# A change to a kernel

A Trainium2 kernel in raw Bass. Each change is traced through the code before it is run; then its result is given, and at the end why.

## The inputs

From the reference program:

~~~python
D_MODEL = 1024
BATCH = 1
SEQ = 256
DEPTH = 1
GRID_W = 64
SSM_HEADS = 16
SSM_HEAD_DIM = 64
SSM_INNER = SSM_HEADS * SSM_HEAD_DIM
SSM_GROUPS = 2
SSM_STATE = 128
SSM_CONV = 5
SSM_CHUNK = 128
CONV_CH = SSM_INNER + 2 * SSM_GROUPS * SSM_STATE
ATTN_HEADS = 8
ATTN_KV_HEADS = 2
ATTN_HEAD_DIM = 128
ATTN_Q_WIDTH = ATTN_HEADS * ATTN_HEAD_DIM
ATTN_KV_WIDTH = ATTN_KV_HEADS * ATTN_HEAD_DIM
ATTN_Q_BLOCK = 128
ROPE_THETA = 10000.0
ROPE_AXIS_DIM = ATTN_HEAD_DIM // 2
N_BRANCHES = 2
Z_END = SSM_INNER
XBC_END = Z_END + CONV_CH
DTF_END = XBC_END + SSM_HEADS
DTB_END = DTF_END + SSM_HEADS
Q_END = DTB_END + ATTN_Q_WIDTH
K_END = Q_END + ATTN_KV_WIDTH
V_END = K_END + ATTN_KV_WIDTH
IN_COLS = V_END + N_BRANCHES * D_MODEL
SPLITS = [Z_END, XBC_END, DTF_END, DTB_END, Q_END, K_END, V_END]
N_EXPERTS = 32
TOP_K = 4
D_EXPERT = D_MODEL
SWIGLU_LIMIT = 7.0
SWIGLU_ALPHA = 1.702
MOE_BLOCK = 128
NORM_EPS = 1e-6
kernel_name = "hybrid_ssd_axial_gqa_moe_encoder"
~~~

The reference program's inputs, by name, type and shape:

~~~text
x: float32 [1, 256, 1024]
g_mix: float32 [1, 1024]
w_in: float32 [1, 1024, 6176]
conv_w: float32 [1, 5, 1536]
conv_b: float32 [1, 1536]
dt_bias_f: float32 [1, 16]
dt_bias_b: float32 [1, 16]
a_log_f: float32 [1, 16]
a_log_b: float32 [1, 16]
d_skip: float32 [1, 16]
g_ssm: float32 [1, 1024]
q_norm_g: float32 [1, 128]
k_norm_g: float32 [1, 128]
w_br_ssm: float32 [1, 1024, 1024]
w_br_attn: float32 [1, 1024, 1024]
w_out: float32 [1, 1024, 1024]
g_ffn: float32 [1, 1024]
w_router: float32 [1, 1024, 32]
b_router: float32 [1, 32]
w_mlp1: float32 [1, 32, 1024, 2048]
b_mlp1: float32 [1, 32, 2048]
w_mlp2: float32 [1, 32, 1024, 1024]
b_mlp2: float32 [1, 32, 1024]
g_final: float32 [1024]
~~~

## The kernel

This version passes the check below. Parts that the changes do not touch are left out, as marked.

~~~python
import math
import concourse.bass as bass
from concourse import mybir
from contextlib import ExitStack
F32 = mybir.dt.float32
I32 = mybir.dt.int32
ALU = mybir.AluOpType
ACT = mybir.ActivationFunctionType
AXX = mybir.AxisListType.X
P = 128
D = 1024
SEQ = 256
TT = SEQ // P
KD = D // P
NH = 16
HD = 64
NST = 128
CONV = 5
PAD = (CONV - 1) // 2
XBC_TILES = (D + 2 * 2 * NST) // P
AH = 8
KVH = 2
AD = 128
XBC0 = D
DT0 = XBC0 + XBC_TILES * P
Q0 = DT0 + 2 * NH
G0 = Q0 + AH * AD + 2 * KVH * AD
NE = 32
TOPK = 4
DE = D
LIMIT = 7.0
WARM = 4
ALPHA = 1.702
EPS = 1e-6
CAP = 64
NPASS = SEQ // CAP
NEG = -1e30
NO_LOGIT = -3e38
PICKED = -2e38
UW = 256
UNIT = KD * UW
RING_MIX = 10
SUMS = 4
RING = 16
PAIRS = RING // 2
PAIR_ORDER = (7, 3, 4, 0, 6, 5, 1, 2)
EXP_UNITS = 12
EXP_PAIRS = EXP_UNITS // 2
SPLIT_PAIRS = (KD // 2 - 1, EXP_PAIRS - 1)
HALVED = (PAIRS, PAIRS + 1)
BODY = 4
AWAY_PAIRS = (13, 15)
RING_PAIRS = tuple(g for g in range(BODY * EXP_PAIRS) if g not in AWAY_PAIRS)
BF16 = mybir.dt.bfloat16
U_XBC, U_Z, U_K, U_Q, U_V, U_G, U_BA, U_BS, U_O = 0, 6, 10, 11, 15, 16, 24, 28, 32
N_MIX = 36
R_GMIX, R_GSSM, R_GFFN, R_CB, R_CW = 0, 8, 16, 24, 36
N_ROWS = R_CW + CONV * XBC_TILES
C_ID, C_ONE, C_LE = (P * i for i in range(3))
C_FIRST = 2 * P
C_IOTA = 3 * P
C_GE, C_NEGF, C_ZERO, C_NEGB = (C_IOTA + CAP + P * i for i in range(4))
C_COS = C_NEGB + P
C_SIN = C_COS + TT * AD
N_CONST = C_SIN + TT * AD
SLAB = 212000
def shape_constants():
    import numpy as np
    r = np.arange(P)
    c = np.zeros((P, N_CONST), np.float32)
    c[:, C_ID:C_ID + P] = r[:, None] == r[None, :]
    c[:, C_LE:C_LE + P] = r[:, None] <= r[None, :]
    c[:, C_GE:C_GE + P] = r[:, None] >= r[None, :]
    c[:, C_ONE:C_ONE + P] = 1.0
    c[:, C_NEGF:C_NEGF + P] = np.where(r[:, None] > r[None, :], NEG, 0.0)
    c[:, C_NEGB:C_NEGB + P] = np.where(r[:, None] < r[None, :], NEG, 0.0)
    c[:, C_IOTA:C_IOTA + CAP] = np.arange(1, CAP + 1)[None, :]
    half = AD // 4
    inv = np.float32(10000.0) ** (-np.arange(0, AD // 2, 2, dtype=np.float32) / np.float32(AD // 2))
    tok = np.arange(SEQ)
    for axis, pos in enumerate((tok // 64, tok % 64)):
        ang = (pos.astype(np.float32)[:, None] * inv).astype(np.float32)
        cos, sin = np.cos(ang).astype(np.float32), np.sin(ang).astype(np.float32)
        for t in range(TT):
            for h, sign in ((0, -1.0), (1, 1.0)):
                o = t * AD + axis * 2 * half + h * half
                c[:, C_COS + o:C_COS + o + half] = cos[t * P:(t + 1) * P]
                c[:, C_SIN + o:C_SIN + o + half] = sign * sin[t * P:(t + 1) * P]
    return c
def encoder_layer(nc, x, g_mix, w_in, conv_w, conv_b, dt_bias_f, dt_bias_b, a_log_f, a_log_b, d_skip,
                  g_ssm, q_norm_g, k_norm_g, w_br_ssm, w_br_attn, w_out, g_ffn, w_router, b_router,
                  w_mlp1, b_mlp1, w_mlp2, b_mlp2, g_final, consts, out):
    with ExitStack() as ctx:
        base = -(-nc.sbuf_base // 32) * 32
        ctx.enter_context(nc.sbuf_tensor("slab", [P, (SLAB + 32) // 4], F32))
        top = [base]
        place_of = {}
        def sb(name, shape, dt=F32, at=None):
            size = int(math.prod(shape[1:])) * mybir.dt.size(dt)
            off = top[0] if at is None else at
            place_of[name] = off
            if at is None:
                top[0] += -(-size // 32) * 32
                assert top[0] <= base + SLAB
            return nc.alloc_sbuf_tensor_at(name, shape, dt, offset=off)
        def sem(name):
            return ctx.enter_context(nc.semaphore(name))
        acs_d = nc.dram_tensor("acs_rows", [32, SEQ], F32, kind="Internal").ap()
        bank = [ctx.enter_context(nc.psum_tensor(f"bank{i}", [P, 512], F32)) for i in range(8)]
        ring = sb("ring", [P, RING, UNIT])
        over = sb("over", [P, (RING - RING_MIX) * UNIT], at=place_of["ring"] + RING_MIX * UNIT * 4)
        sig = over[:, 0:4096].rearrange("p (m l) -> p m l", m=16)
        roped = over[:, 0:2560].rearrange("p (t n) -> p t n", t=TT)
        xbcT = over[:, 4096:7168].rearrange("p (m l) -> p m l", m=XBC_TILES)
        siluz = over[:, 7168:9216].rearrange("p (m l) -> p m l", m=KD)
        b1raw = over[0:NE, 7168:9216]
        b1v = b1raw.rearrange("e (b a p i) -> e b a i p", b=2, a=2, i=4)
        qk = over[:, 9216:11776].rearrange("p (t n) -> p t n", t=TT)
        kT = over[:, 11776:12288].rearrange("p (h l) -> p h l", h=KVH)
        xres = sb("xres", [P, TT, D])
        hN = sb("hN", [P, TT, D])
        hT = sb("hT", [P, KD, SEQ])
        cst = sb("cst", [P, N_CONST])
        wdt = sb("wdt", [P, KD, 2 * NH])
        dtv = sb("dtv", [P, TT, 32])
        dta = sb("dta", [P, TT, 32])
        dtu = sb("dtu", [P, TT, 32])
        acsN = sb("acsN", [P, TT, 32])
        nacs = sb("nacs", [P, TT, 32])
        acsT = sb("acsT", [32, SEQ])
        prm = sb("prm", [P, P])
        dske = sb("dske", [8, P])
        sel = sb("sel", [P, 32])
        mix_only = sb("mix_only", [P, UNIT], at=place_of["cst"] + 4 * C_GE)
        assert place_of["mix_only"] + 4 * UNIT <= top[0]
        prmT = sb("prmT", [P, N_ROWS + 8])
        dskr = sb("dskr", [8, 2])
        b1T = sb("b1T", [P, NE, 16])
        wr = sb("wr", [P, KD, NE])
        vec = sb("vec", [P, 2 * NH + 2 * NH + NE + 2 * AD])
        dtb_b, alog_b, brt_b = vec[:, 0:32], vec[:, 32:64], vec[:, 64:96]
        kg_b, qg_b = vec[:, 96:224], vec[:, 224:352]
        stat = sb("stat", [P, 64])
        arena = sb("arena", [P, 10000])
        vN = arena[:, 0:512].rearrange("p (t n) -> p t n", t=TT)
        qT = arena[:, 512:2560].rearrange("p (h l) -> p h l", h=AH)
        cb = arena[:, 2560:3584].rearrange("p (g i l) -> p g i l", g=2, i=TT)
        ebuf = arena[:, 3584:5120].rearrange("p (h l) -> p h l", h=2)
        gbuf = arena[:, 5120:7168].rearrange("p (b h i l) -> p b h i l", b=2, h=2, i=TT)
        prob = arena[:, 7168:7680].rearrange("p (t s) -> p t s", t=TT)
        probT = arena[:, 7680:8192].rearrange("p (i q) -> p i q", i=TT)
        ropeb = arena[:, 3584:4096].rearrange("p (t n) -> p t n", t=TT)
        dtp = arena[:, 7168:7424]
        seg_even = arena[:, 8192:9216]
        seg_first = over[:, 2560:3584]
        seg_odd = over[:, 9216:10240]
        xp = arena[:, 8192:9232].rearrange("p (b m l) -> p b m l", b=2, m=2)
        sqacc = arena[:, 9232:9488]
        sqb = arena[:, 9488:9744]
        rB = arena[:, 9744:10000]
        gfr = arena[0:4, 0:256].rearrange("a (p j) -> a j p", j=2)
        slotW = arena[:, 0:512].rearrange("p (b t s) -> p b t s", b=2, t=TT)
        x32 = arena[:, 512:1024].rearrange("p (k s) -> p k s", k=KD)
        ga = arena[:, 1024:1536]
        ub = arena[:, 1536:2048]
        act32 = ub.rearrange("p (k s) -> p k s", k=KD)
        wT = arena[0:NE, 9536:9792]
        gfin = arena[:, 2048:3072]
        b2s = arena[0:NE, 2048:3072]
        grow = arena[NE:NE + 1, 2048:3072]
        sg = arena[:, 3072:3584]
        wide = arena[:, 3584:5632]
        hb3 = sb("hb3", [P, TT, D], BF16, at=place_of["arena"] + 4 * 3584)
        hs = arena[:, 4608:5632]
        ysb = arena[:, 5632:6144]
        slotWT = arena[:, 6656:6912]
        lastWT = arena[:, 9536:9792]
        AWAY = {26: mix_only[:, :], 27: hN[:, :, :].rearrange("p t d -> p (t d)"),
                30: hT[:, :, :].rearrange("p k l -> p (k l)"), 31: xres[:, :, :].rearrange("p t d -> p (t d)")}
        lg36 = arena[:, 6912:6984].rearrange("p (t e) -> p t e", t=TT)
        lgt = lg36[:, :, 0:NE]
        left36 = arena[:, 6984:7056].rearrange("p (t e) -> p t e", t=TT)
        top8 = arena[:, 7056:7072].rearrange("p (t e) -> p t e", t=TT)
        expl = arena[:, 7072:7136].rearrange("p (t e) -> p t e", t=TT)
        shifted = arena[:, 7136:7138]
        x1T = hN[:, :, :].rearrange("p t d -> p (t d)").rearrange("p (k l) -> p k l", k=KD)
        slot0 = slotW[:, 1, :, 0:CAP]
        m_leb = sb("m_leb", [P, P], BF16, at=place_of["arena"] + 4 * 9360)
        onesb = sb("onesb", [P, P], BF16, at=place_of["arena"] + 4 * 9424)
        msk = sb("msk", [P, TT, NE], BF16, at=place_of["arena"] + 4 * 9488)
        ssq = sb("ssq", [P, TT, 4], at=place_of["arena"] + 4 * 9520)
        hb1 = sb("hb1", [P, TT, D], BF16, at=place_of["arena"] + 4 * 7184)
        hb2 = sb("hb2", [P, TT, D], BF16, at=place_of["arena"] + 4 * (7184 + 1024))
        hb = (hb1, hb2, hb3)
        slotP = sb("slotP", [P, 2, TT, CAP], BF16, at=place_of["arena"] + 4 * (7184 + 2048))
        rankm = sb("rankm", [P, TT, NE])
        wtok = sb("wtok", [P, TT, NE])
        cnt = sb("cnt", [P, 2])
        over_i = sb("over_i", [P, 1], I32)
        ident = cst[:, C_ID:C_ID + P]
        m_le = cst[:, C_LE:C_LE + P]
        m_ge = cst[:, C_GE:C_GE + P]
        ones = cst[:, C_ONE:C_ONE + P]
        iota = cst[:, C_IOTA:C_IOTA + CAP]
        slot_full = [sem(f"slot_full{i}") for i in range(RING_MIX)]
        pair_full = [sem(f"pair_full{i}") for i in range(PAIRS)]
        half_full = [sem(f"half_full{h}") for h in range(2)]
        away_full = sem("away_full")
        unit_done = sem("unit_done")
        c_in = sem("c_in"); warm_ready = sem("warm_ready"); first_in = sem("first_in"); x_in = [sem(f"x_in{t}") for t in range(TT)]; row_in = sem("row_in"); b1_in = sem("b1_in")
        vec_in = sem("vec_in"); dsk_in = sem("dsk_in"); wdt_in = sem("wdt_in"); late_in = sem("late_in")
        gfin_ready = sem("gfin_ready"); gain_psum = sem("gain_psum"); rows_done = sem("rows_done"); out_done = sem("out_done")
        act_step = sem("act_step"); dve_step = sem("dve_step"); pool_step = sem("pool_step")
        moe_dve_step = sem("moe_dve_step")
        dsk_ready = sem("dsk_ready"); prm_ready = sem("prm_ready"); prm_taken = sem("prm_taken")
        xsq_ready = sem("xsq_ready"); xr_ready = sem("xr_ready"); xT_psum = sem("xT_psum"); xT_low = sem("xT_low"); xT_high = sem("xT_high"); xrB_psum = sem("xrB_psum")
        xg_ready = sem("xg_ready")
        hT_ready = sem("hT_ready")
        unit_taken = sem("unit_taken")
        conv_done = sem("conv_done"); silu_done = sem("silu_done")
        dt_psum = sem("dt_psum"); dt_in = sem("dt_in"); dt_exp = sem("dt_exp"); a_ready = sem("a_ready")
        acs_psum = sem("acs_psum"); acsN_ready = sem("acsN_ready"); sel_ready = sem("sel_ready"); acsT_psum = sem("acsT_psum")
        acsT_ready = sem("acsT_ready"); dtp_psum = sem("dtp_psum"); dtp_ready = sem("dtp_ready")
        acs_stored = sem("acs_stored"); seg_in = [sem(f"seg_in{b}") for b in range(2)]
        xN_psum = sem("xN_psum"); xN_ready = sem("xN_ready"); cb_psum = sem("cb_psum"); cb_ready = sem("cb_ready")
        qsq_ready = sem("qsq_ready"); qr_ready = sem("qr_ready"); roped_ready = sem("roped_ready")
        qT_psum = sem("qT_psum"); qT_ready = sem("qT_ready")
        seg_masked = sem("seg_masked"); seg_exp = sem("seg_exp"); g_ready = sem("g_ready")
        sc_psum = sem("sc_psum"); sc_max = sem("sc_max"); sc_exp = sem("sc_exp"); prob_ready = sem("prob_ready")
        probT_psum = sem("probT_psum"); probT_ready = sem("probT_ready")
        o_psum = sem("o_psum"); o_ready = sem("o_ready")
        y_psum = sem("y_psum"); yz_ready = sem("yz_ready"); ysq_ready = sem("ysq_ready"); ysq_added = sem("ysq_added")
        yg_ready = sem("yg_ready")
        yr_ready = sem("yr_ready"); diag_ready = sem("diag_ready"); rB_psum = sem("rB_psum")
        ssq_psum = sem("ssq_psum"); ssq_ready = sem("ssq_ready"); rB_ready = sem("rB_ready")
        mix_ready = sem("mix_ready"); x1sq_ready = sem("x1sq_ready"); x1sum_ready = sem("x1sum_ready")
        x1r_ready = sem("x1r_ready"); x1T_last = sem("x1T_last"); h2T_psum = sem("h2T_psum"); h2T_ready = sem("h2T_ready")
        lg_psum = sem("lg_psum"); lmax_ready = sem("lmax_ready"); lexp_ready = sem("lexp_ready")
        msk_ready = sem("msk_ready"); rank_psum = sem("rank_psum");
        x0_psum = sem("x0_psum"); x0_ready = sem("x0_ready")
        w_ready = sem("w_ready"); wT_psum = sem("wT_psum"); wT_ready = sem("wT_ready")
        route_ready = sem("route_ready")
        p_ready = sem("p_ready"); x_psum = sem("x_psum"); x32_ready = sem("x32_ready")
        left_done = sem("left_done"); right_done = sem("right_done")
        left_h = sem("left_h"); right_h = sem("right_h")
# ... lines 246 to 254 left out
        def mix_slot(n):
            return n % RING_MIX
        def turn(g, first):
            return RING_PAIRS.index(g) if first else g - len(AWAY_PAIRS)
        def pair_at(g, first=False):
            return PAIR_ORDER[turn(g, first) % PAIRS]
        def unit_at(u, first=False):
            if first and u in AWAY:
                return AWAY[u]
            return ring[:, 2 * pair_at(u // 2, first) + u % 2, :]
        def mix_full(eng, n):
            eng.wait_ge(slot_full[mix_slot(n)], 16 * (n // RING_MIX + 1))
        def moe_full(eng, i, u):
            g = u // 2
            eng.wait_ge(pair_full[pair_at(g)], 16 * (turn(g, False) // PAIRS + 1) + i * (16 * BODY * EXP_PAIRS // PAIRS))
        def first_full(eng, u):
            g = u // 2
            if u in AWAY:
                eng.wait_ge(away_full, 16 * (4 if u == 31 else 3))
            elif g in HALVED and u % 2 == 1:
                eng.wait_ge(half_full[HALVED.index(g)], 16)
            else:
                eng.wait_ge(pair_full[pair_at(g, True)], 16 * (turn(g, True) // PAIRS + 1))
        def unit_used(eng, i, u):
            eng.wait_ge(left_done, i * (BODY * EXP_UNITS) + (u + 1))
            eng.wait_ge(right_done, i * (BODY * EXP_UNITS) + (u + 1))
        def cols(w, c0):
            return w.rearrange("(k p) n -> p k n", p=P)[:, :, c0:c0 + UW]
# ... lines 283 to 300 left out
        def seg_rows(g):
            if g == 1:
                return seg_first
            return seg_odd if g % 2 else seg_even
        w1v = w_mlp1[0].rearrange("e (a p j) n -> e a p (j n)", p=P, j=2)
        w2v = w_mlp2[0].rearrange("e (a p j) n -> e a p (j n)", p=P, j=4)
        def pair_src(e, r):
            if r < KD // 2:
                return w1v[bass.ds(e, 1), r, :, :].rearrange("a p n -> (a p) n")
            return w2v[bass.ds(e, 1), r - KD // 2, :, :].rearrange("a p n -> (a p) n")
        def half_src(e, r, h):
            if r < KD // 2:
                return w_mlp1[0].rearrange("e (a p j) n -> e a j p n", p=P, j=2)[e, r, h]
            return w_mlp2[0].rearrange("e (a p h j) n -> e a h p (j n)", p=P, h=2, j=2)[e, r - KD // 2, h]
        def pair_dst(p):
            return ring[:, 2 * p:2 * p + 2, :].rearrange("p s n -> p (s n)")
        def k_view(s):
            return ring[:, s, :].rearrange("p (k n) -> p k n", k=KD)
        def by_row_pairs(row):
            return row.rearrange("p (a q j) -> p a j q", j=2, q=P)
        def in_row_order(row):
            return row.rearrange("p (a j q) -> p a j q", j=2, q=P)
        def fin(tile, q):
            return tile[:, q // 2, (q % 2) * 512:(q % 2 + 1) * 512]
        def chain(eng, semaphore, base=0):
            n = [0]
            def link(ins):
                n[0] += 1
                ins.then_inc(semaphore, 1)
                eng.wait_ge(semaphore, base + n[0])
            def post(ins):
                n[0] += 1
                ins.then_inc(semaphore, 1)
            link.count, link.post = n, post
            return link
        block = ctx.enter_context(nc.Block())
        @block.sync
        def _(sp):
            def load_moe(i, g):
                p = pair_at(g)
                sp.dma_start(pair_dst(p), pair_src(i * BODY + g // EXP_PAIRS, g % EXP_PAIRS)).then_inc(pair_full[p], 16)
# ... lines 342 to 345 left out
            def load_seg(g):
                sp.dma_start(seg_rows(g), acs_d[4 * g:4 * g + 4, :].rearrange("r l -> (r l)").partition_broadcast(P)).then_inc(seg_in[g % 2], 16)
# ... lines 348 to 376 left out
            def load_first(g):
                p = pair_at(g, True)
                sp.dma_start(pair_dst(p), pair_src(g // EXP_PAIRS, g % EXP_PAIRS)).then_inc(pair_full[p], 16)
            def load_away(u):
                g = u // 2
                sp.dma_start(AWAY[u], half_src(g // EXP_PAIRS, g % EXP_PAIRS, u % 2)).then_inc(away_full, 16)
            sp.wait_ge(y_psum, KD)
            load_away(26)
            for g in range(PAIRS):
                first_free(pair_at(g, True))
                load_first(g)
# ... lines 388 to 390 left out
            load_away(27)
            for g in HALVED:
                p = pair_at(g, True)
                for h, done in ((0, pair_full[p]), (1, half_full[HALVED.index(g)])):
                    unit_used(sp, 0, 2 * (turn(g, True) - PAIRS) + h)
                    sp.dma_start(ring[:, 2 * p + h, :], half_src(g // EXP_PAIRS, g % EXP_PAIRS, h)).then_inc(done, 16)
            for t, g in enumerate(RING_PAIRS[PAIRS + len(HALVED):], len(HALVED)):
                unit_used(sp, 0, 2 * RING_PAIRS[t] + 1)
                load_first(g)
# ... lines 400 to 405 left out
            with sp.Fori(1, NE // BODY - 1) as i:
                for g in range(BODY * EXP_PAIRS):
                    unit_used(sp, i, 2 * (g - PAIRS) + 1)
                    load_moe(i, g)
            for g in range(BODY * EXP_PAIRS):
                unit_used(sp, NE // BODY - 1, 2 * (g - PAIRS) + 1)
                r = g - (BODY - 1) * EXP_PAIRS
                if r in SPLIT_PAIRS:
                    p = pair_at(g)
                    sp.dma_start(ring[:, 2 * p, :], half_src(NE - 1, r, 0)).then_inc(pair_full[p], 16)
                    sp.dma_start(ring[:, 2 * p + 1, :], half_src(NE - 1, r, 1)).then_inc(half_full[SPLIT_PAIRS.index(r)], 16)
                else:
                    load_moe(NE // BODY - 1, g)
# ... lines 419 to 436 left out
        def _(pe):
# ... lines 438 to 458 left out
            def first_unit():
                mix_full(pe, 0)
                w = k_view(mix_slot(0))
                for k in range(KD):
                    pe.wait_ge(hT_ready, k + 1)
                    for a in range(2):
                        last = nc.tensor.matmul(bank[0][:, a * 256:(a + 1) * 256], w[:, k, a * P:(a + 1) * P], hT[:, k, :],
                                                start=(k == 0 and a == 0), stop=(k == KD - 1), skip_group_check=True)
                last.then_inc(unit_done, 1)
            def b1_transposes():
                pe.wait_ge(b1_in, 16)
                for m in range(16):
                    o = (m // KD) * KD + 2 * (m % 4) + (m // 4) % 2
                    last = nc.tensor.transpose(bank[7][:, o * NE:(o + 1) * NE], b1v[:, m // KD, (m // 4) % 2, m % 4, :],
                                               ident[0:NE, 0:NE])
                last.then_inc(prm_ready, 1)
# ... lines 475 to 502 left out
            last.then_inc(dtp_psum, 1)
            unit(U_Z, rhs=hT)
            pe.wait_ge(dtp_ready, 1)
            pe.wait_ge(sel_ready, 1)
            for t in range(TT):
                last = nc.tensor.matmul(bank[6][:, 256 + t * 32:256 + (t + 1) * 32], dtp[:, t * P:(t + 1) * P], sel[:, :],
                                        start=True, stop=True)
            last.then_inc(dt_psum, 1)
            for n in range(U_Z + 1, U_K):
                unit(n, rhs=hT)
            pe.wait_ge(silu_done, 4)
            for b in range(4):
                t = b // 2
                for jj in range(4):
                    j = (b % 2) * 4 + jj
                    last = nc.tensor.transpose(bank[2 + b][:, jj * P:(jj + 1) * P], xbcT[:, j, t * P:(t + 1) * P], ident)
                last.then_inc(xN_psum, 1)
            pe.wait_ge(silu_done, 6)
            pe.wait_ge(dt_in, 1)
            for g in range(2):
                for i in range(TT):
                    last = nc.tensor.matmul(bank[6 + g][:, i * 256:(i + 1) * 256], xbcT[:, 8 + g, i * P:(i + 1) * P],
                                            xbcT[:, 10 + g, :], start=True, stop=True)
                last.then_inc(cb_psum, 1)
            unit(U_K, tokens=hT)
            pe.wait_ge(a_ready, 1)
            pe.wait_ge(cb_ready, 2)
            pe.wait_ge(c_in, 16)
            f, b_ = slice(0, NH), slice(NH, 2 * NH)
            sums = bank[7][:, 0:64].rearrange("p (d t h) -> p d t h", d=2, t=TT)
            nc.tensor.matmul(sums[:, 0], m_le, dta[:, :, f], start=True, stop=False, skip_group_check=True)
            nc.tensor.matmul(sums[:, 1], m_ge, dta[:, :, b_], start=False, stop=False, skip_group_check=True)
            nc.tensor.matmul(sums[:, 0, 1, :], ones, dta[:, 0, f], start=False, stop=True, skip_group_check=True)
            nc.tensor.matmul(sums[:, 1, 0, :], ones, dta[:, 1, b_], start=False, stop=True, skip_group_check=True).then_inc(acs_psum, 1)
            unit(U_Q, tokens=hT)
            pe.wait_ge(acsN_ready, 2)
            for t in range(TT):
                last = nc.tensor.transpose(bank[7][0:32, 256 + t * P:256 + (t + 1) * P], acsN[:, t, :], ident)
            last.then_inc(acsT_psum, 1)
            def qk_transposes(v):
                pe.wait_ge(roped_ready, v + 1)
                if v == 4:
                    pe.wait_ge(qT_ready, 1)
                for hh in range(2):
                    for t in range(TT):
                        last = nc.tensor.transpose(bank[2 + v % 4][:, hh * 256 + t * P:hh * 256 + (t + 1) * P],
                                                   roped[:, t, v * 256 + hh * P:v * 256 + (hh + 1) * P], ident)
                last.then_inc(qT_psum, 1)
            pe.wait_ge(xN_ready, 4)
            qk_transposes(0)
            for v in range(1, 4):
                unit(U_Q + v, tokens=hT)
                qk_transposes(v)
            unit(U_V, tokens=hT)
            def scores(h):
                if h >= 1:
                    pe.wait_ge(sc_exp, h)
                for t in range(TT):
                    last = nc.tensor.matmul(bank[4][:, t * 256:(t + 1) * 256], qT[:, h, t * P:(t + 1) * P],
                                            kT[:, h // (AH // KVH), :], start=True, stop=True)
                last.then_inc(sc_psum, 1)
            pe.wait_ge(qT_ready, 3)
            scores(0)
            for g in range(8):
                unit(U_G + g, rhs=hT)
                if g == 0:
                    qk_transposes(4)
                pe.wait_ge(prob_ready, g + 1)
                if g >= 1:
                    pe.wait_ge(probT_ready, g)
                for i in range(TT):
                    for t in range(TT):
                        last = nc.tensor.transpose(bank[5][:, i * 256 + t * P:i * 256 + (t + 1) * P],
                                                   prob[:, t, i * P:(i + 1) * P], ident)
                last.then_inc(probT_psum, 1)
                if g < 7:
                    if g + 1 in (4, 6):
                        pe.wait_ge(qT_ready, 4 + (g + 1) // 6)
                    scores(g + 1)
                if g >= 1:
                    pe.wait_ge(yz_ready, 2 * g - 1)
                for hh in range(2):
                    pe.wait_ge(g_ready, 2 * g + hh + 1)
                    for i in range(TT):
                        last = nc.tensor.matmul(bank[7][hh * HD:(hh + 1) * HD, 0:256],
                                                hN[:, i, (2 * g + hh) * HD:(2 * g + hh + 1) * HD],
                                                gbuf[:, g % 2, hh, i, :], start=(i == 0), stop=(i == TT - 1))
                last.then_inc(y_psum, 1)
                pe.wait_ge(probT_ready, g + 1)
                if g >= 1:
                    pe.wait_ge(o_ready, g)
                for i in range(TT):
                    kv = g // (AH // KVH)
                    last = nc.tensor.matmul(bank[6][:, 0:256], vN[:, i, kv * AD:(kv + 1) * AD], probT[:, i, :],
                                            start=(i == 0), stop=(i == TT - 1))
                last.then_inc(o_psum, 1)
            pe.wait_ge(o_ready, 7)
            unit(U_BA, rhs=qT, last_in=lambda: pe.wait_ge(o_ready, 8))
            pe.wait_ge(ysq_added, 8)
            for t in range(TT):
                last = nc.tensor.matmul(bank[7][:, 256 + t * 16:272 + t * 16], sqacc[:, t * P:(t + 1) * P], ones[:, 0:16],
                                        start=True, stop=True)
            last.then_inc(ssq_psum, 1)
            unit(U_BA + 1, rhs=qT)
            unit(U_BA + 2, rhs=qT)
            pe.wait_ge(diag_ready, 1)
            nc.tensor.matmul(bank[7][:, 256:512], ones, sqb, start=True, stop=True).then_inc(rB_psum, 1)
            unit(U_BA + 3, rhs=qT)
            pe.wait_ge(yg_ready, 8)
            for n in range(U_BS, U_O):
                unit(n, rhs=xbcT)
            def first_out_unit():
                n = U_O
                mix_full(pe, n)
                pe.wait_ge(unit_taken, n - 1)
                w = k_view(mix_slot(n))
                for u in range(4):
                    pe.wait_ge(mix_ready, u + 1)
                    for a in range(2):
                        for k in (2 * u, 2 * u + 1):
                            last = nc.tensor.matmul(bank[n % 2][:, a * 256:(a + 1) * 256], hT[:, k, a * P:(a + 1) * P], w[:, k, :],
                                                    start=(k == 0 and a == 0), stop=(k == KD - 1), skip_group_check=True)
                last.then_inc(unit_done, 1)
            def x1_transposes(u):
                pe.wait_ge(unit_taken, U_O + u + 1)
                for kk in range(2):
                    o = bank[0][:, 0:256] if (u, kk) == (3, 1) else bank[2 + u][:, kk * 256:(kk + 1) * 256]
                    for t in range(TT):
                        last = nc.tensor.transpose(o[:, t * P:(t + 1) * P],
                                                   xres[:, t, u * UW + kk:(u + 1) * UW:2], ident)
                last.then_inc(h2T_psum, 1)
            def router(u):
                pe.wait_ge(h2T_ready, u + 1)
                for k in (2 * u, 2 * u + 1):
                    if k == KD - 1:
                        pe.wait_ge(x1T_last, 1)
                    for t in range(TT):
                        last = nc.tensor.matmul(bank[6][:, t * NE:(t + 1) * NE], x1T[:, k, t * P:(t + 1) * P], wr[:, k, :],
                                                start=(k == 0 and t == 0), stop=(k == KD - 1), skip_group_check=True)
                return last
            first_out_unit()
            unit(U_O + 1, tokens=hT)
            x1_transposes(0)
            unit(U_O + 2, tokens=hT)
            x1_transposes(1)
            pe.wait_ge(late_in, 16)
            router(0)
            unit(U_O + 3, tokens=hT)
            x1_transposes(2)
            router(1)
            x1_transposes(3)
            router(2)
            router(3).then_inc(lg_psum, 1)
            def rows_in_sums(q, h):
                o = slice(h * 256, (h + 1) * 256)
                return nc.tensor.matmul(bank[SUMS + q][:, o], ident, fin(xres, q)[:, o], start=(h == 0), stop=False, skip_group_check=True)
            pe.wait_ge(h2T_ready, 4)
            rows_in_sums(0, 0)
            rows_in_sums(0, 1)
            rows_in_sums(1, 0)
            pe.wait_ge(msk_ready, 1)
            nc.tensor.matmul(bank[7][:, 0:NE], m_leb[:, :], msk[:, 0, :], start=True, stop=True)
            nc.tensor.matmul(bank[7][:, NE:2 * NE], onesb[:, :], msk[:, 0, :], start=True, stop=False)
            nc.tensor.matmul(bank[7][:, NE:2 * NE], m_leb[:, :], msk[:, 1, :], start=False, stop=True)
            nc.tensor.matmul(bank[7][:, 2 * NE:3 * NE], onesb[:, :], msk[:, 0, :], start=True, stop=False)
            nc.tensor.matmul(bank[7][:, 2 * NE:3 * NE], onesb[:, :], msk[:, 1, :], start=False, stop=True).then_inc(rank_psum, 1)
            rows_in_sums(1, 1)
            rows_in_sums(2, 0)
            def first_gather(k0, k1, b):
                for k in range(k0, k1):
                    for t in range(TT):
                        last = nc.tensor.matmul(bank[b][:, (k - k0) * CAP:(k - k0 + 1) * CAP], xres[:, t, (k // 2) * UW + k % 2:(k // 2 + 1) * UW:2],
                                                slot0[:, t, :], start=(t == 0), stop=(t == TT - 1))
                return last
            def gather(par, b):
                for k in range(KD):
                    for t in range(TT):
                        for part in (2, 1, 0):
                            last = nc.tensor.matmul(bank[b][:, k * CAP:(k + 1) * CAP], hb[part][:, t, k * P:(k + 1) * P],
                                                    slotP[:, par, t, :], start=(t == 0 and part == 2),
                                                    stop=(t == TT - 1 and part == 0))
                return last
            def slot_transposes(par, b):
                for t in range(TT):
                    last = nc.tensor.transpose(bank[b][:, t * P:(t + 1) * P], slotW[:, par, t, :], ident)
                return last
            def combine(q, stop=False, wT_=slotWT):
                rows = slice((q % 2) * CAP, (q % 2 + 1) * CAP)
                return nc.tensor.matmul(bank[SUMS + q][:, :], wT_[rows, (q // 2) * P:(q // 2 + 1) * P],
                                        ysb[rows, :], start=False, stop=stop, skip_group_check=True)
            def half_product(b, side, tokens, w, start, stop):
                return nc.tensor.matmul(bank[b][side * CAP:(side + 1) * CAP, :], tokens, w,
                                        start=start, stop=stop, skip_group_check=True)
            def last_full(q):
                if q // 2 in SPLIT_PAIRS and q % 2 == 1:
                    pe.wait_ge(half_full[SPLIT_PAIRS.index(q // 2)], 16 * 2)
                else:
                    moe_full(pe, NE // BODY - 1, (BODY - 1) * EXP_UNITS + q)
            def up_unit(i, c, q, final=False, body0=False):
                u = c * EXP_UNITS + q
                if final:
                    last_full(q)
                elif body0:
                    first_full(pe, u)
                else:
                    moe_full(pe, i, u)
                w = unit_at(u, body0)
                for b in range(2):
                    for side, half_done, unit_half in ((0, left_h, left_done), (1, right_h, right_done)):
                        n = 2 * b + side
                        mm = half_product(b, side, x32[:, q, :], w[:, n * 512:(n + 1) * 512], q == 0, q == KD - 1)
                        if b == 0 and q == KD - 1:
                            mm.then_inc(half_done, 1)
                        if b == 1:
                            mm.then_inc(unit_half, 1)
            def down_unit(i, c, q, final=False, body0=False):
                u = c * EXP_UNITS + q
                j = q - KD
                if final:
                    last_full(q)
                elif body0:
                    first_full(pe, u)
                else:
                    moe_full(pe, i, u)
                w = unit_at(u, body0)
                for ii in range(2):
                    for side, unit_half in ((0, left_done), (1, right_done)):
                        o = ii * D + side * 512
                        mm = half_product(2, side, act32[:, 2 * (2 * (j % 2) + ii) + j // 2, :], w[:, o:o + 512],
                                          j == 0 and ii == 0, j == 3 and ii == 1)
                        if ii == 1:
                            mm.then_inc(unit_half, 1)
            def transposes(b):
                for j in range(4):
                    last = nc.tensor.transpose(bank[b][:, j * P:(j + 1) * P], hs[:, b * 512 + j * P:b * 512 + (j + 1) * P], ident)
                return last
            def weights_T():
                for t in range(TT):
                    last = nc.tensor.transpose(bank[3][0:NE, t * P:(t + 1) * P], wtok[:, t, 0:NE], ident)
                last.then_inc(wT_psum, 1)
            def bias_products(t):
                pe.wait_ge(wT_ready, 1)
                for hf in range(2):
                    nc.tensor.matmul(bank[SUMS + 2 * t + hf][:, :], wT[:, t * P:(t + 1) * P],
                                     b2s[:, hf * 512:(hf + 1) * 512], start=False, stop=False, skip_group_check=True)
            def gain_rows(h):
                if h == 1:
                    pe.wait_ge(gfin_ready, 1)
                nc.tensor.matmul(bank[3][:, :], ones[NE:NE + 1, :], grow[:, h * 512:(h + 1) * 512], start=True, stop=True).then_inc(gain_psum, 1)
            def first_expert():
                pe.wait_ge(pw_ready, 1)
                for q in range(KD):
                    if q in (0, 2):
                        pe.wait_ge(x0_ready, 1 + q // 2)
                    if q == 2:
                        first_gather(4, KD, 3).then_inc(x_psum, 1)
                    if q == 4:
                        pe.wait_ge(x32_ready, 1)
                    up_unit(0, 0, q, body0=True)
                rows_in_sums(2, 1)
                pe.wait_ge(hs_ready, 1)
                transposes(0).then_inc(t_psum, 1)
                pe.wait_ge(hs_ready, 2)
                transposes(1).then_inc(t_psum, 1)
                pe.wait_ge(route_ready, 1)
                rows_in_sums(3, 0)
                rows_in_sums(3, 1).then_inc(rows_done, 1)
                pe.wait_ge(hb_ready, 3)
                pe.wait_ge(p_ready, 2)
                gather(1, 3).then_inc(x_psum, 1)
                down_units(0, 0, body0=True)
            def down_units(i, c, final=False, body0=False):
                e = i * BODY + c
                for q in range(KD, EXP_UNITS):
                    if q == KD:
                        pe.wait_ge(actT_ready, 2 * e + 1)
                    elif q == KD + 2:
                        pe.wait_ge(actT_ready, 2 * e + 2)
                        if not final:
                            slot_transposes(c % 2, 1).then_inc(pw_psum, 1)
                    down_unit(i, c, q, final, body0)
            def expert(i, c, final=False, body0=False, bias_too=False, gain_too=False):
                e = i * BODY + c
                pe.wait_ge(pw_ready, e + 1)
                pe.wait_ge(x32_ready, e + 1)
                for q in range(KD):
                    up_unit(i, c, q, final, body0)
                    if bias_too and q == 1:
                        pe.wait_ge(late_in, 16 * 3)
                        weights_T()
                    if bias_too and q in (3, 5):
                        bias_products(q // 4)
                    if gain_too and q in (1, 3):
                        gain_rows(q // 2)
                    if final and q == 5:
                        slot_transposes(c % 2, 3).then_inc(pw_psum, 1)
                for b in range(2):
                    pe.wait_ge(hs_ready, 2 * e + (b + 1))
                    transposes(b).then_inc(t_psum, 1)
                pe.wait_ge(ys_ready, e)
                for q in range(4):
                    combine(q)
                if gain_too:
                    pe.wait_ge(gfin_ready, 2)
                if not final:
                    pe.wait_ge(p_ready, e + 2)
                    gather((c + 1) % 2, 3).then_inc(x_psum, 1)
                down_units(i, c, final, body0)
            pe.wait_ge(p_ready, 1)
            first_gather(0, 2, 3).then_inc(x0_psum, 1)
            first_gather(2, 4, 2).then_inc(x0_psum, 1)
            first_expert()
            for c in range(1, BODY):
                expert(0, c, body0=True)
            with pe.Fori(1, NE // BODY - 1) as i:
                for c in range(BODY):
                    expert(i, c)
            for c in range(BODY):
                expert(NE // BODY - 1, c, final=(c == BODY - 1), bias_too=(c == 0), gain_too=(c == 1))
            pe.wait_ge(ys_ready, NE)
            pe.wait_ge(pw_ready, NE + 1)
            for q in range(4):
                combine(q, stop=True, wT_=lastWT).then_inc(c_psum, 1)
            pe.wait_ge(route_ready, 1)
            again = pe.value_load(over_i[0:1, 0:1], min_val=0, max_val=1)
            with pe.If(again > 0):
                nc.tensor.transpose(bank[3][:, 0:P], ident, ident).then_inc(over_left, 1)
                nc.tensor.transpose(bank[3][:, 0:P], ident, ident).then_inc(over_y, 1)
                with pe.Fori(0, NE) as e:
                    for r in range(NPASS - 1):
                        n = e * (NPASS - 1) + (r + 1)
                        pe.wait_ge(over_place, n)
                        gather(0, 3)
                        slot_transposes(0, 2).then_inc(over_x, 1)
                        pe.wait_ge(over_xr, n)
                        pe.wait_ge(over_full, n * (16 * EXP_PAIRS) - 16 * 2)
                        for k in range(KD):
                            cols_k = ring[:, k, :].rearrange("p (b a c i) -> p b a i c", b=2, a=2, i=4)
                            for m in range(16):
                                o = (m % KD) * CAP
                                last = nc.tensor.matmul(bank[m // 8][:, o:o + CAP],
                                                        cols_k[:, m // KD, m % 2, (m % KD) // 2, :], x32[:, k, :],
                                                        start=(k == 0 and m % 8 == 0), stop=(k == KD - 1 and m % 8 == 7),
                                                        skip_group_check=True)
                        last.then_inc(over_h, 1)
                        pe.wait_ge(over_act, n)
                        pe.wait_ge(over_wT, n)
                        pe.wait_ge(over_full, n * (16 * EXP_PAIRS))
                        for side in range(2):
                            for k in range(KD):
                                a, i = k // 4, k % 4
                                o = (i % 2) * D + side * 512
                                last = half_product(2, side, act32[:, 2 * i + a, :], ring[:, 2 * a + i // 2, o:o + 512],
                                                    k == 0, k == KD - 1)
                            if side == 0:
                                last.then_inc(over_left, 1)
                        last.then_inc(over_y, 1)
                        pe.wait_ge(over_ys, n)
                        for q in range(4):
                            last = combine(q, stop=True)
                        last.then_inc(over_c, 1)
        @block.scalar
        def _(act):
            link = chain(act, act_step)
            act.dma_start(cst[:, 0:C_FIRST], consts[:, 0:C_FIRST]).then_inc(first_in, 16)
            act.wait_ge(pool_step, 1)
            nc.scalar.activation(stat[:, 22:23], stat[:, 40:41], ACT.Square)
            for r, src in ((R_GMIX, g_mix[0].rearrange("(k p) -> k p", p=P)), (R_GSSM, g_ssm[0].rearrange("(k p) -> k p", p=P)),
                           (R_GFFN, g_ffn[0].rearrange("(k p) -> k p", p=P)), (R_CB, conv_b[0].rearrange("(k p) -> k p", p=P)),
                           (R_CW, conv_w[0].rearrange("j (k p) -> (j k) p", p=P))):
                act.dma_start(prm[r:r + src.shape[0], :], src).then_inc(row_in, 16)
            for t in range(TT):
                act.wait_ge(x_in[t], 16)
                nc.scalar.activation(hN[:, t, :], xres[:, t, :], ACT.Square, accum_out=stat[:, t:t + 1]).then_inc(xsq_ready, 1)
            for b in range(2):
                act.wait_ge(xT_psum, 3 + b)
                nc.scalar.activation(hT[:, 4 + 2 * b:6 + 2 * b, :], bank[4 + b][:, :].rearrange("p (k l) -> p k l", k=2),
                                     ACT.Copy).then_inc(xT_high, 1)
            act.wait_ge(prm_ready, 1)
            nc.scalar.activation(prmT[:, :], bank[6][:, 0:N_ROWS + 8], ACT.Copy).then_inc(prm_taken, 1)
            act.dma_start(b1raw, b_mlp1[0]).then_inc(b1_in, 16)
            act.dma_start(wdt[:, :, :], w_in[0].rearrange("(k p) n -> p k n", p=P)[:, :, DT0:DT0 + 2 * NH]).then_inc(wdt_in, 16)
            at = 0
            for v in (dt_bias_f, dt_bias_b, a_log_f, a_log_b, b_router, k_norm_g, q_norm_g):
                act.dma_start(vec[:, at:at + v.shape[1]], v[0].partition_broadcast(P)).then_inc(vec_in, 16)
                at += v.shape[1]
            act.dma_start(wr[:, :, :].rearrange("p (a j) n -> p a (j n)", j=2),
                          w_router[0].rearrange("(a p j) n -> p a (j n)", p=P, j=2)).then_inc(late_in, 16)
            act.dma_start(cst[:, C_FIRST:N_CONST], consts[:, C_FIRST:N_CONST]).then_inc(c_in, 16)
            def b1_copy():
                act.wait_ge(prm_ready, 2)
                nc.scalar.activation(b1T[:, :, :], bank[7][:, :].rearrange("p (m e) -> p e m", m=16), ACT.Copy).then_inc(prm_taken, 1)
            def silu(u):
                act.wait_ge(conv_done, u + 1)
                nc.scalar.activation(xbcT[:, 2 * u:2 * u + 2, :], xbcT[:, 2 * u:2 * u + 2, :], ACT.Silu).then_inc(silu_done, 1)
# ... lines 898 to 927 left out
            def qk_square(v, n):
                act.wait_ge(unit_done, n + 1)
                nc.scalar.activation(qk[:, :, v * 256:(v + 1) * 256], bank[n % 2][:, :].rearrange("p (t c) -> p t c", t=TT),
                                     ACT.Copy).then_inc(unit_taken, 1)
                act.wait_ge(unit_taken, n + 1)
                nc.scalar.activation(roped[:, :, v * 256:(v + 1) * 256], qk[:, :, v * 256:(v + 1) * 256], ACT.Square).then_inc(qsq_ready, 1)
            def qT_copy(v):
                act.wait_ge(qT_psum, v + 1)
                dst = kT if v == 0 else qT[:, 2 * v - 2:2 * v, :]
                nc.scalar.activation(dst, bank[2 + v % 4][:, :].rearrange("p (h l) -> p h l", h=2), ACT.Copy).then_inc(qT_ready, 1)
# ... lines 938 to 949 left out
            def seg_exps(g):
                for hh in range(2):
                    act.wait_ge(seg_masked, 2 * g + hh + 1)
                    nc.scalar.activation(ebuf[:, hh, :], ebuf[:, hh, :], ACT.Exp).then_inc(seg_exp, 1)
            def score_exps(h):
                act.wait_ge(sc_max, h + 1)
                if h >= 1:
                    act.wait_ge(probT_psum, h)
                for t in range(TT):
                    last = nc.scalar.activation(prob[:, t, :], bank[4][:, t * 256:(t + 1) * 256], ACT.Exp,
                                                bias=stat[:, 12 + t:13 + t], scale=float(AD) ** -0.5,
                                                accum_out=stat[:, 14 + t:15 + t])
                last.then_inc(sc_exp, 1)
# ... lines 963 to 1020 left out
                def slot_copy():
                    act.wait_ge(pw_psum, e + 1)
                    nc.scalar.activation(lastWT if final else slotWT, bank[3 if final else 1][:, 0:256], ACT.Copy).then_inc(pw_ready, 1)
# ... lines 1024 to 1073 left out
            def rsqrt_mean(o, n, count):
                link(nc.gpsimd.tensor_scalar(stat[:, o:o + n], stat[:, o:o + n], 1.0 / count, EPS, ALU.mult, ALU.add))
                return nc.gpsimd.tensor_tensor(stat[:, o:o + n], stat[:, o:o + n], stat[:, 40:40 + n], ALU.pow)
# ... lines 1077 to 1095 left out
        def _(dve):
            link = chain(dve, dve_step)
            V = nc.vector
# ... lines 1099 to 1176 left out
            def seg_mask(g):
                dve.wait_ge(seg_in[g % 2], 16 * (g // 2 + 1))
                for hh in range(2):
                    h = 2 * g + hh
                    e, b = ebuf[:, hh, :], seg_rows(g)[:, hh * 512:(hh + 1) * 512]
                    f0, b0 = nacs[:, 0, h:h + 1], nacs[:, 0, NH + h:NH + h + 1]
                    f1, b1 = nacs[:, 1, h:h + 1], nacs[:, 1, NH + h:NH + h + 1]
                    V.scalar_tensor_tensor(e[:, 0:256], b[:, 0:256], f0, cst[:, C_NEGF:C_NEGF + 256], ALU.add, ALU.add)
                    V.scalar_tensor_tensor(e[:, 256:384], b[:, 256:384], b0, cst[:, C_NEGB:C_NEGB + P], ALU.add, ALU.add)
                    V.scalar_tensor_tensor(e[:, 384:512], b[:, 128:256], f1, cst[:, C_NEGF:C_NEGF + P], ALU.add, ALU.add)
                    V.scalar_tensor_tensor(e[:, 512:768], b[:, 256:512], b1, cst[:, C_ZERO:C_ZERO + 256], ALU.add, ALU.add).then_inc(seg_masked, 1)
# ... lines 1188 to 1201 left out
            def score_max(h):
                dve.wait_ge(sc_psum, h + 1)
                link(V.tensor_reduce(stat[:, 12:14], bank[4][:, :].rearrange("p (t s) -> p t s", t=TT), AXX, ALU.max))
                V.tensor_scalar(stat[:, 12:14], stat[:, 12:14], -(float(AD) ** -0.5), None, ALU.mult).then_inc(sc_max, 1)
            def prob_norm(h):
                dve.wait_ge(sc_exp, h + 1)
                link(V.reciprocal(stat[:, 16:18], stat[:, 14:16]))
                for t in range(TT):
                    last = V.tensor_scalar(prob[:, t, :], prob[:, t, :], stat[:, 16 + t:17 + t], None, ALU.mult)
                last.then_inc(prob_ready, 1)
# ... lines 1212 to 1250 left out
            def x1T_copy(u):
                dve.wait_ge(h2T_psum, u + 1)
                kk = 2 if u < 3 else 1
                V.tensor_tensor(x1T[:, 2 * u:2 * u + kk, :], bank[2 + u][:, 0:kk * 256].rearrange("p (k l) -> p k l", k=kk),
                                prmT[:, R_GFFN + 2 * u:R_GFFN + 2 * u + kk].unsqueeze(2).to_broadcast([P, kk, SEQ]),
                                ALU.mult).then_inc(h2T_ready, 1)
# ... lines 1257 to 1300 left out
            def first_tokens(k0, k1, b):
                n = k1 - k0
                return V.tensor_tensor(x32[:, k0:k1, :], bank[b][:, 0:n * CAP].rearrange("p (k s) -> p k s", k=n),
                                       prmT[:, R_GFFN + k0:R_GFFN + k1].unsqueeze(2).to_broadcast([P, n, CAP]), ALU.mult)
            def first_residual(t):
                dve.wait_ge(hb_ready, 1)
                for j in range(2):
                    last = V.scalar_tensor_tensor(in_row_order(hs3[:, t, :])[:, :, j, :], by_row_pairs(xres[:, t, :])[:, :, j, :], r_tok[t],
                                                  in_row_order(hb1[:, t, :])[:, :, j, :], ALU.mult, ALU.subtract)
                return last
# ... lines 1311 to 1329 left out
            def place(e, c, shift=0):
                for t in range(TT):
                    rk = rankm[:, t, bass.ds(e, 1)]
                    wk = wtok[:, t, bass.ds(e, 1)]
                    if shift:
                        link2(V.tensor_scalar(shifted[:, t:t + 1], rk, -float(shift), None, ALU.add))
                        rk = shifted[:, t:t + 1]
                    V.tensor_scalar(slotP[:, c % 2, t, :], iota, rk, None, ALU.is_equal)
                    V.tensor_scalar(slotW[:, c % 2, t, 0:CAP], iota, rk, wk, ALU.is_equal, ALU.mult)
                    last = V.tensor_scalar(slotW[:, c % 2, t, CAP:P], iota, rk, wk, ALU.is_equal, ALU.mult)
                return last
            def tokens_in(b):
                return V.tensor_tensor(x32, bank[b][:, :].rearrange("p (k s) -> p k s", k=KD),
                                       prmT[:, R_GFFN:R_GFFN + KD].unsqueeze(2).to_broadcast([P, KD, CAP]), ALU.mult)
            def activations(step, e, h):
                bias = b1T[:, bass.ds(e, 1), :].rearrange("p a m -> p (a m)")
                def side(x):
                    return x.rearrange("p (i a s) -> p i a s", i=4, a=2)[:, :, h, :]
# ... lines 1348 to 1359 left out
            def gate_up(step, e, ga_sem):
                bias = b1T[:, bass.ds(e, 1), :].rearrange("p a m -> p (a m)")
                V.tensor_tensor(ga.rearrange("p (m s) -> p m s", m=KD), bank[0][:, :].rearrange("p (m s) -> p m s", m=KD),
                                bias[:, 0:KD].unsqueeze(2).to_broadcast([P, KD, CAP]), ALU.add)
                step(V.tensor_tensor(ub.rearrange("p (m s) -> p m s", m=KD), bank[1][:, :].rearrange("p (m s) -> p m s", m=KD),
                                     bias[:, KD:2 * KD].unsqueeze(2).to_broadcast([P, KD, CAP]), ALU.add))
                V.tensor_scalar(ga, ga, LIMIT, None, ALU.min).then_inc(ga_sem, 1)
                step(V.tensor_scalar(ub, ub, LIMIT, -LIMIT, ALU.min, ALU.max))
                step(V.scalar_tensor_tensor(ub, ub, 1.0, ga, ALU.add, ALU.mult))
            def expert(i, c, final):
                e = i * BODY + c
                step = chain(dve, moe_dve_step, e * LINKS)
                if not final:
                    dve.wait_ge(pw_ready, e + 1)
                    place(e + 1, c + 1).then_inc(p_ready, 1)
                for h in range(2):
                    activations(step, e, h)
                if not final:
                    dve.wait_ge(x_psum, e + 2)
                    tokens_in(3).then_inc(x32_ready, 1)
                assert step.count[0] == LINKS
            LINKS = 2 * 4
# ... lines 1382 to 1387 left out
            OSTEPS = TT + 3
# ... lines 1389 to 1412 left out
_INS = ["x", "g_mix", "w_in", "conv_w", "conv_b", "dt_bias_f", "dt_bias_b", "a_log_f", "a_log_b", "d_skip",
        "g_ssm", "q_norm_g", "k_norm_g", "w_br_ssm", "w_br_attn", "w_out", "g_ffn", "w_router", "b_router",
        "w_mlp1", "b_mlp1", "w_mlp2", "b_mlp2", "g_final"]
_OUT = ((1, SEQ, D), "float32")
def kernel(**inputs):
# ... lines 1418 to 1423 left out
    for name in _INS:
        a = _np.ascontiguousarray(inputs[name])
        arrays[f"in_{name}_dram"] = a
        args.append(nc.dram_tensor(f"in_{name}_dram", a.shape, _mybir.dt.from_np(a.dtype), kind="ExternalInput").ap())
    c = shape_constants()
    arrays["shape_constants_dram"] = c
    args.append(nc.dram_tensor("shape_constants_dram", c.shape, _mybir.dt.from_np(c.dtype), kind="ExternalInput").ap())
    args.append(nc.dram_tensor("out_dram", _OUT[0], _mybir.dt.from_np(_np.dtype(_OUT[1])), kind="ExternalOutput").ap())
# ... lines 1432 to 1435 left out
~~~

## The check

Each version is built for the chip and then run in the instruction-level simulator with its race detector on. The run must end, and the outputs must be finite and agree with the reference within bounds. A version can fail by a data race, a semaphore race, a deadlock, NaN or inf, wrong values, a read of memory that it has not written, or a refusal by the build. The simulator fills memory that was never written with NaN and refuses most reads of bytes that still belong to an earlier tile.

## Change 1, to the kernel above

~~~diff
--- before.py
+++ after.py
@@ -47,7 +47,7 @@
 EXP_UNITS = 12
 EXP_PAIRS = EXP_UNITS // 2
 SPLIT_PAIRS = (KD // 2 - 1, EXP_PAIRS - 1)
-HALVED = (PAIRS, PAIRS + 1)
+HALVED = ()
 BODY = 4
 AWAY_PAIRS = (13, 15)
 RING_PAIRS = tuple(g for g in range(BODY * EXP_PAIRS) if g not in AWAY_PAIRS)
~~~

### Trace

1. The diff has one hunk, one line: `HALVED = (PAIRS, PAIRS + 1)`, that is (8, 9), becomes `()`. The printed users are `first_full` on the PE side, the SP loop `for g in HALVED:`, and the SP loop over `RING_PAIRS[PAIRS + len(HALVED):]` with its start value `len(HALVED)`. Objects touched are ring pairs, `pair_full`, `half_full`, `left_done` and `right_done`.

2. Which loads disappear? The loop `for g in HALVED:` ran for g = 8 and 9. Each trip issued two DMAs, one per half of the pair. Half 0 posted 16 to `pair_full[p]`, and half 1 posted 16 to `half_full[HALVED.index(g)]`. With the empty tuple none of these four DMAs is issued here, and the waits `unit_used(sp, 0, 2 * (turn(g, True) - PAIRS) + h)` go with them.

3. Are pairs 8 and 9 still loaded? `RING_PAIRS` is 0..12, 14, 16..23, which is 22 entries. The following loop now takes `RING_PAIRS[8:]` with t from 0: (0, 8), (1, 9), (2, 10), and so on to (13, 23). Before, it began at (2, 10). So g = 8 and 9 now go through `load_first`, and from t = 2 on every pairing of t and g is as before. No weights are missing.

4. Does `load_first(8)` overwrite bytes still in use? `turn(8, True)` is 8, so p is `PAIR_ORDER[0]` = 7, the place of g = 0. The wait is `unit_used(sp, 0, 2 * RING_PAIRS[0] + 1)`, giving `left_done` >= 2 and `right_done` >= 2. Those counts come from the b == 1 products of units 0 and 1, and the Trainium skill's TensorE page states that matmuls complete in program order. All reads of pair 7 are therefore over. For g = 9, p = 3 and the counts are 4, covering units 2 and 3. The middle trip (8, 16) has turn 14, p = `PAIR_ORDER[6]` = 1, and waits for 18, the end of pair 8's successor position g = 8; that is unchanged. The last trip (13, 23) waits on `RING_PAIRS[13]` = 14, count 30, also unchanged.

5. Do the `pair_full` counts still fit? For u = 16 and 17, `first_full` no longer meets `g in HALVED` and waits for `pair_full[7]` >= 16 * (8 // 8 + 1) = 32. The first fill gives 16 and `load_first(8)` gives 16, so 32 is reached once the whole pair has landed. Before, half 0 supplied that same second 16. The running totals for `moe_full` are therefore the same, and `HALVED.index(g)` is never evaluated on the empty tuple.

6. Who else uses `half_full`? The last body has `SPLIT_PAIRS` = (KD // 2 - 1, EXP_PAIRS - 1) = (3, 5). At g = 21 and g = 23, r is 3 and 5, and SP issues `half_src(NE - 1, r, 1)` with `.then_inc(half_full[SPLIT_PAIRS.index(r)], 16)`. Each of the two semaphores gets 16 there.

7. What does the reader of these halves wait for? `last_full(q)` executes `pe.wait_ge(half_full[SPLIT_PAIRS.index(q // 2)], 16 * 2)` when `q // 2` is 3 or 5 and q is odd, so at q = 7 and q = 11. The 32 was 16 from the HALVED loop plus 16 from the split load. This literal does not depend on `HALVED`. After the change `half_full[0]` rises to 16 and stops, and `half_full[1]` likewise.

8. Could an unprinted SP line supply the other 16? Lines 388 to 390, 400 to 405 and 419 to 436 are left out. The printed increments of the passing version already total exactly 32, and nothing printed suggests another, conditional on `HALVED`.

9. Is the wait reached? `expert(NE // BODY - 1, c, final=(c == BODY - 1), ...)` sets `final` for c = 3, and `up_unit` then calls `last_full(q)` for every q. At q = 7 PE stands at `half_full[0]` >= 32 on every input and every schedule. The last products never raise `left_h` and `right_h`, so the final activations, `combine(q, stop=True, wT_=lastWT)` and the output behind them cannot follow.

10. Weighing: placement, reuse of the ring and `pair_full` all close. The `half_full` shortage is certain and comes before any output. The forecast is a hang of the tensor queue in the last expert, with 16 counted where 32 is awaited.

Verdict before the run: it deadlocks (chance of passing: 3 in 100).

### Result

The version deadlocked.

~~~text
DeadlockException: Deadlock detected!
simulate(): machine quiescent with 48 timeline(s) still parked — deadlock:
  core 0 I-3195: parked on SemWait { wait: SyncWait { sync_type: semaphore, id: 118, ant_name: Some("half_full0"), wait_mode: sem_ge_imm, wait_value: Some(32), wait_reg: None }, receive_overhead_ns: 29 }
  core 0 I-4376: parked on SemWait { wait: SyncWait { sync_type: semaphore, id: 223, ant_name: Some("left_h"), wait_mode: sem_ge_imm, wait_value: Some(32), wait_reg: None }, receive_overhead_ns: 4 }
  core 0 I-4520: parked on SemWait { wait: SyncWait { sync_type: semaphore, id: 250, ant_name: Some("fsq_ready"), wait_mode: sem_ge_imm, wait_value: Some(2), wait_reg: None }, receive_overhead_ns: 35 }
~~~

## Trying a fix

Steps 6 and 7 found this fault: the message parks a wait on half_full0 at wait_value 32, the literal `16 * 2` in `last_full`, while only the split loads still post to `half_full`, 16 each. The same literal serves `half_full[1]`. The wait has to be 16.

~~~diff
--- before.py
+++ after.py
@@ -696,5 +696,5 @@
             def last_full(q):
                 if q // 2 in SPLIT_PAIRS and q % 2 == 1:
-                    pe.wait_ge(half_full[SPLIT_PAIRS.index(q // 2)], 16 * 2)
+                    pe.wait_ge(half_full[SPLIT_PAIRS.index(q // 2)], 16)
                 else:
                     moe_full(pe, NE // BODY - 1, (BODY - 1) * EXP_UNITS + q)
~~~

With `HALVED` empty, each `half_full` semaphore gets exactly one DMA, the split load of the last expert, so 16 means that its odd half has landed. The even half still goes through `pair_full`, whose totals are unchanged. The waits of `load_first(8)` and `load_first(9)` cover both units of the old pair. What remains is a left-out line that counts on the halves, or a race in the new whole-pair loads; both look unlikely. Chance of passing: 93 in 100.

The patched version passed the check.

The run confirms that one increment of 16 meets each of the two waits in `last_full`, and that the whole-pair loads of g = 8 and 9 bring no race in the simulator; the patched version was not run on a chip. The patch cures the fault and gives up neither order nor any part of the change. No other printed wait needs mending. The literal 16 fits only while `HALVED` is empty: with its two entries back, it could pass before the split load.

## Why change 1 failed

The rule comes from the code: a wait for a semaphore value that the program's increments never reach does not end. Before the change, the two entries of `HALVED` gave each `half_full` semaphore an earlier increment, which `last_full` counted in. On a chip (not run) the same wait would not be met either, and the Trainium skill's page on debugging hangs names unsatisfiable waits as a cause.

The trace in hindsight. The forecast was right, by the right cause. Steps 6 and 7 decided it, and step 9 placed the stop at the right wait.

Step 4 has a false part: "The middle trip (8, 16)" that "waits for 18, the end of pair 8's successor position". g = 16 stands at index 14 of `RING_PAIRS`, so t = 6; `unit_used` takes unit 2 * 6 + 1 = 13 and waits for 14, the end of g = 6. The verdict does not depend on it.

Step 8 rested partly on left-out lines; the deadlock shows that none of them supplied another 16 to `half_full0`, and the patched version passed with one increment counted on each semaphore.

To carry over. When a constant that drives a loop of semaphore increments changes in length, recount every wait on those semaphores whose value does not follow from that constant, including waits in code that never names it.
